# A change to a kernel

A Trainium2 kernel in raw Bass. Each change is traced through the code before it is run; then its result is given, and at the end why.

## The inputs

From the reference program:

~~~python
D_MODEL = 1024
BATCH = 1
SEQ = 1024
DEPTH = 1
DEC_BATCH = 8
DEC_SEQ = 16
PAST_LEN = 256
CHUNK = 64
HEAD_DIM = 64
ATTN_SCALE = HEAD_DIM ** -0.5
NEG_INF = -1e30
EPS = 1e-6
A_HEADS = 8
A_WIDTH = A_HEADS * HEAD_DIM
A_BACK_CHUNKS = 8
A_PAST = A_BACK_CHUNKS * CHUNK
A_BAND = (A_BACK_CHUNKS + 1) * CHUNK
REL_CLIP = 256
REL_SIZE = (CHUNK - 1) + REL_CLIP + 1
B_HEADS = 8
B_KV_HEADS = 2
B_GROUP = B_HEADS // B_KV_HEADS
B_WIDTH = B_HEADS * HEAD_DIM
B_KV_WIDTH = B_KV_HEADS * HEAD_DIM
B_WINDOW = 128
B_BACK_CHUNKS = B_WINDOW // CHUNK
B_PAST = B_BACK_CHUNKS * CHUNK
B_BAND = (B_BACK_CHUNKS + 1) * CHUNK
MIX_WIDTH = A_WIDTH + B_WIDTH
IN_WIDTH = 3 * A_WIDTH + B_WIDTH + 2 * B_KV_WIDTH
PEER_HEADS = 8
N_KEYS = 128
N_EXPERTS = N_KEYS * N_KEYS
PEER_TOPK = 16
D_KEY = 256
D_HALF = D_KEY // 2
PEER_BLOCK = 128
kernel_name = "hymba_chunk_band_swa_peer_stream_step"
_drawn_inputs = setup_inputs
def setup_inputs(seed: int = 0) -> dict:
    key = jax.random.key(seed)
    ks = jax.random.split(key, 20)
    f32 = jnp.float32
    la = min(A_PAST, PAST_LEN)
    lb = min(B_WINDOW, PAST_LEN)
    def nrm(k, shape, scale):
        return jax.random.normal(k, shape, f32) * scale
    return {
        "x_prompt": nrm(ks[0], (BATCH, SEQ, D_MODEL), 1.0),
        "x_sample": nrm(ks[1], (DEC_BATCH, DEC_SEQ, D_MODEL), 1.0),
        "cache_a_k": nrm(ks[2], (DEPTH, DEC_BATCH, la, A_HEADS, HEAD_DIM), 1.0),
        "cache_a_v": nrm(ks[3], (DEPTH, DEC_BATCH, la, A_HEADS, HEAD_DIM), 1.0),
        "cache_b_k": nrm(ks[4], (DEPTH, DEC_BATCH, lb, B_KV_HEADS, HEAD_DIM), 1.0),
        "cache_b_v": nrm(ks[5], (DEPTH, DEC_BATCH, lb, B_KV_HEADS, HEAD_DIM), 1.0),
        "norm1_g": 1.0 + nrm(ks[6], (DEPTH, D_MODEL), 0.02),
        "w_in": nrm(ks[7], (DEPTH, D_MODEL, IN_WIDTH), D_MODEL ** -0.5),
        "rel_bias": nrm(ks[8], (DEPTH, A_HEADS, REL_SIZE), 0.1),
        "sinks": nrm(ks[9], (DEPTH, B_HEADS), 0.5),
        "out_norm_a_g": 1.0 + nrm(ks[10], (DEPTH, A_WIDTH), 0.02),
        "out_norm_b_g": 1.0 + nrm(ks[11], (DEPTH, B_WIDTH), 0.02),
        "w_out": nrm(ks[12], (DEPTH, MIX_WIDTH, D_MODEL), MIX_WIDTH ** -0.5),
        "norm2_g": 1.0 + nrm(ks[13], (DEPTH, D_MODEL), 0.02),
        "w_query": nrm(ks[14], (DEPTH, D_MODEL, PEER_HEADS * D_KEY), D_MODEL ** -0.5),
        "sub_keys": nrm(ks[15], (DEPTH, PEER_HEADS, 2, N_KEYS, D_HALF), D_HALF ** -0.5),
        "expert_u": nrm(ks[16], (DEPTH, N_EXPERTS, D_MODEL), D_MODEL ** -0.5),
        "expert_v": nrm(ks[17], (DEPTH, N_EXPERTS, D_MODEL), PEER_HEADS ** -0.5),
        "norm_f_g": 1.0 + nrm(ks[18], (D_MODEL,), 0.02),
    }
def setup_inputs(seed=0):
    import zlib
    import numpy as np
    out = dict(_drawn_inputs(seed))
    spreads = {}
    factors = {'out_norm_a_g': 9.629, 'out_norm_b_g': 9.61, 'norm2_g': 8.95, 'norm_f_g': 8.414}
    for name, (base, spread) in spreads.items():
        noise = np.random.default_rng([zlib.crc32(name.encode()), seed]).standard_normal(out[name].shape)
        drawn = base * np.exp(spread * noise) if base else spread * noise
        out[name] = __import__('jax').numpy.asarray(drawn.astype(out[name].dtype))
    for name, factor in factors.items():
        out[name] = (out[name] * factor).astype(out[name].dtype)
    return out
~~~

## The kernel

This version passes the check below. Parts that the changes do not touch are left out, as marked.

~~~python
import concourse.bass as bass
from concourse import mybir
from concourse.alu_op_type import AluOpType as ALU
from contextlib import ExitStack
F32 = mybir.dt.float32
U32 = mybir.dt.uint32
BF16 = mybir.dt.bfloat16
ACT = mybir.ActivationFunctionType
AX_X = mybir.AxisListType.X
P = 128
D = 1024
KD = D // P
HD = 64
H = 8
AW = H * HD
NT_PROMPT = 8
NT = 9
W_IN = 3 * AW + AW + 4 * HD
A_BLK = 5
A_KEYS = A_BLK * P
B_KEYS = 2 * P
STREAMS = 8
FR = 16
CA = 256
CB = 128
EPS = 1e-6
SCALE = HD ** -0.5
NEG = -1e30
LOWEST = -3.0e38
NKEYS = 128
TOPK = 16
ROWS = [TOPK // (i + 1) for i in range(TOPK)]
CAND = sum(ROWS)
SLOTS = H * TOPK
RING = 10
QSP = 2
FOURS = SLOTS // 4
COLLECT_AT, SQUARES_AT, FINISH_AT = 1, 4, 5
PE_ORDER = [("x2T",)] + [s for k in range(4) for s in [("q", k, l) for l in range(4)] + [("keys", k)]] + [("turn",)]
PE_AT = {1: [("x2T",)], 27: [("turn",)]}
ACT_AT = {0: [("norm",)], 2: [("x2T",)], 26: [("gates",)], 28: [("turned",)]}
for k in range(4):
    PE_AT[2 + 5 * k] = [("q", k, 0), ("q", k, 1)]
    PE_AT[3 + 5 * k] = [("q", k, 2), ("q", k, 3)]
    PE_AT[4 + 5 * k] = [("keys", k)]
    ACT_AT[4 + 5 * k] = [("q", k)]
    ACT_AT[5 + 5 * k] = [("keys", k)]
ACT_ORDER = [s for f in sorted(ACT_AT) for s in ACT_AT[f]]
SELECT_AT, SELECT_FOURS = 5, 21
STEP_LENGTH = {"halves": 4, "sums": 6, "best": 3, "experts": 6}
SELECTION = []
# ... lines 52 to 54 left out
DVE_AT = {0: [("norm",)], 1: [("split",)]}
select_length = sum(STEP_LENGTH[s[0]] for s in SELECTION)
before = 0
# ... lines 58 to 63 left out
DVE_ORDER = [s for f in sorted(DVE_AT) for s in DVE_AT[f]]
ARENA = 56000
V_RING, VB_RING = 6, 3
Z_IN = 3 * AW + P
BLOCKS = (0, 1, 3, 4, 2)
PIECES = range(7)
PIECE_AT = {m: m for m in PIECES}
OUT_ORDER = ((1, 0, 2), (1, 1, 3), (0, 0, 6), (0, 1, 7))
S_A, S_B = slice(0, CA + FR), slice(CA + 2 * FR, CA + 3 * FR + CB)
S_KEYS = S_B.stop
class Chain:
    def __init__(self, eng, sem):
        self.eng, self.sem, self.n = eng, sem, 0
    def restart(self):
        self.settle()
        self.eng.sem_clear(self.sem)
        self.n = 0
    def mark(self, ins):
        ins.then_inc(self.sem, 1)
        self.n += 1
    def pass_on(self):
        self.eng.sem_inc(self.sem, 1)
        self.n += 1
        self.settle()
    def settle(self):
        self.eng.wait_ge(self.sem, self.n)
# ... lines 90 to 102 left out
def build(nc, ins, outs):
# ... lines 104 to 106 left out
    h_dram = nc.dram_tensor("h_scratch", (NT * P, D), F32, kind="Internal").ap()
    ctx = ExitStack()
    with ctx:
        def sem(name):
            return ctx.enter_context(nc.semaphore(name))
        PS = ctx.enter_context(nc.psum_tensor("PS", [P, 8, 512], F32))
        ident_t = ctx.enter_context(nc.sbuf_tensor("ident", [P, P], F32))
        ident = ident_t[:, :]
        eps = ctx.enter_context(nc.sbuf_tensor("eps", [P, 1], F32))[:, :]
        arena_t = ctx.enter_context(nc.sbuf_tensor("arena", [P, ARENA], F32))
# ... lines 117 to 119 left out
        def carve(*shape):
            n = 1
            for s in shape:
                n *= s
            v = arena_t[:, top[0]:top[0] + n]
            top[0] += n
            assert top[0] <= ARENA, top[0]
            if len(shape) == 2:
                v = v.rearrange("p (a b) -> p a b", a=shape[0])
            return v
# ... lines 130 to 173 left out
        PT, OA, OB, OB_SAMPLE, SSQ, UNIT = 4, 6, 2, 7, 5, 7
# ... lines 175 to 227 left out
        def a_blocks(t):
            return min(t + 1, A_BLK)
        def b_blocks(t):
            return min(t + 1, 2)
        def has_own(t, m):
            return m < 4 and a_blocks(t) == A_BLK
        def owns(pair):
            return sum(has_own(q // 8, q % 8) for q in range(pair + 1))
        def width(t, m):
            return P * (a_blocks(t) if m < 4 else b_blocks(t))
        def flat(bank):
            return PS[:, bank:bank + 2, :].rearrange("p a b -> p (a b)")
        with nc.Block() as block:
            @block.sync
            def _(sp):
# ... lines 243 to 245 left out
                for c in BLOCKS:
                    cols = slice(512 * c, min(512 * c + 512, W_IN))
                    sp.dma_start(w_in_sb[:, :, cols], w_v[:, :, cols]).then_inc(w_in_in[c], 16)
                sp.dma_start(x_sb[1], x_prompt[P:2 * P, :]).then_inc(x_in[1], 16)
# ... lines 250 to 256 left out
                def store_kv(t):
                    sp.wait_ge(z_ready, 5 * t + 5)
                    sample = t == NT_PROMPT
                    rows = slice(0, P) if sample else slice((t - 4) * P, (t - 3) * P)
                    sp.dma_start((ak_s if sample else ak_p)[rows, :], z[:, AW:2 * AW]).then_inc(kv_stored, 16)
                    sp.dma_start((av_s if sample else av_p)[rows, :], v_ring[t % V_RING]).then_inc(kv_stored, 16)
                    if t >= NT_PROMPT - 1:
                        sp.dma_start(bk_s if sample else bk_p, z[:, 3 * AW:Z_IN]).then_inc(kv_stored, 16)
                        sp.dma_start(bv_s if sample else bv_p, vb_ring[t % VB_RING]).then_inc(kv_stored, 16)
                def store_h(t):
                    sp.wait_ge(h_ready, 4 * t + 4)
                    sp.dma_start(h_dram[t * P:(t + 1) * P, :], x_sb[t % 3]).then_inc(h_stored, 16)
                    sp.wait_ge(h_stored, 16 * t + 16)
                def load_keys(b):
                    q = cache_k_in[b % 2]
                    sp.dma_start(ckT_sb[b % 2].rearrange("p a b -> p (a b)"), ckT[b * P:(b + 1) * P, :]).then_inc(q, 16)
                    sp.dma_start(ckbT_sb[b % 2], ckbT[b * P:(b + 1) * P, :]).then_inc(q, 16)
                def load_values(b):
                    q, fr = cache_v_in[b % 2], slice(b * FR, (b + 1) * FR)
                    sp.dma_start(cv_sb[b % 2], cv[b * CA:(b + 1) * CA, :].rearrange("(a p) c -> p a c", p=P)).then_inc(q, 16)
                    sp.dma_start(cvb_sb[b % 2], cvb[b * P:(b + 1) * P, :]).then_inc(q, 16)
                    sp.dma_start(vnew_sb[b % 2][0:FR, :], av_s[fr, :]).then_inc(q, 16)
                    sp.dma_start(vnew_sb[b % 2][32:32 + FR, 0:P], bv_s[fr, :]).then_inc(q, 16)
# ... lines 280 to 304 left out
            @block.gpsimd
            def _(pool):
                ch = Chain(pool, pool_chain)
                ch.mark(pool.memset(ident, 0.0))
                ch.settle()
                pool.memset(eps, EPS).then_inc(ident_ready, 1)
                pool.wait_ge(ident_ready, 1)
                pool.affine_select(out=ident, in_=ident, compare_op=ALU.not_equal, fill=1.0, base=0,
                                   pattern=[[-1, P]], channel_multiplier=1).then_inc(ident_ready, 1)
                pool.wait_ge(ident_ready, 2)
                pool.memset(ones, 1.0).then_inc(masks, 1)
                pool.wait_ge(masks, 1)
                pool.memset(qT[:, KD * P:KD * P + FR], 0.0).then_inc(masks, 1)
                pool.wait_ge(masks, 2)
                pool.wait_ge(const_in, 16 * 5)
                pool.memset(bias_a_sb[0:64, :, A_KEYS - 64:A_KEYS], NEG).then_inc(masks, 1)
                pool.wait_ge(masks, 3)
                pool.memset(bias_a_sb[64:P, :, 0:64], NEG).then_inc(masks, 1)
                pool.wait_ge(masks, 4)
            @block.scalar
            def _(act):
                def norm(t):
                    act.wait_ge(x_in[t % 3], 16 * (t // 3) + 16)
                    if t >= 2:
                        act.wait_ge(ssq_psum, t - 1)
                    if t:
                        act.wait_ge(xT_psum, 2 * t)
                    act.activation(xn_flat, x_sb[t % 3], ACT.Square, accum_out=ss[:, 0:1]).then_inc(ss_ready, 1)
                    act.wait_ge(ss_ready, t + 1)
                    act.activation(rstd[:, 0:1], ss[:, 0:1], ACT.Sqrt, bias=eps, scale=1.0 / D).then_inc(rms_ready, 1)
                def piece(t, k):
                    if k < 2:
# ... lines 337 to 351 left out
                def queries(t):
                    for i, (bank, half) in enumerate(((0, 0), (PT, 1))):
                        act.wait_ge(qkT_psum, 4 * t + 2 * i + 1)
                        act.mul(qT[:, 4 * P * half:4 * P * (half + 1)], PS[:, bank, :], SCALE).then_inc(qT_ready, 1)
                def exps(t, m):
                    w = width(t, m)
                    for h in range(2):
                        c = 2 * m + h
                        act.wait_ge(nm_ready, 8 * t + m + 1)
                        act.activation(sc[2 * (m % 2) + h][:, 0:w], sc[2 * (m % 2) + h][:, 0:w], ACT.Exp,
                                       bias=nm[:, c:c + 1], accum_out=den[:, c:c + 1]).then_inc(e_ready, 1)
                    if m >= 4:
                        act.wait_ge(sd_ready, 4 * t + m - 3)
                        act.activation(es[:, 2 * m - 8:2 * m - 6], sd[:, 2 * m - 8:2 * m - 6], ACT.Exp).then_inc(es_ready, 1)
                def evacuate(t, m):
                    w = min(width(t, m), 4 * P)
                    for h in range(2):
                        act.wait_ge(pT_psum, 16 * t + 2 * m + h + 1)
                        act.wait_ge(o_psum, 8 * t + m)
                        act.copy(pT[:, h, 0:w // P, :].rearrange("p a b -> p (a b)"), PS[:, PT + h, 0:w]).then_inc(pT_ready, 1)
                def evacuate_own(t, m):
                    act.wait_ge(own_psum, owns(8 * t + m))
                    act.copy(pT[:, :, A_BLK - 1, :], PS[:, PT, 0:2 * P].rearrange("p (a b) -> p a b", a=2))\
                       .then_inc(own_ready, 1)
                def output(t, g, bank):
                    if t < NT_PROMPT:
                        act.wait_ge(o_psum, 8 * t + 4 + 4 * g)
                        act.wait_ge(xT_psum, 2 * t + 4)
                    else:
                        act.wait_ge(do_psum, STREAMS)
                    if t:
                        act.wait_ge(wo_psum, 4 * t)
                    half = slice(4 * g, 4 * g + 4)
                    act.copy(oT[:, half, :].rearrange("p a b -> p (a b)"), PS[:, bank, :]).then_inc(oT_ready, 1)
                    act.wait_ge(oT_ready, 2 * t + g + 1)
                    act.activation(xn[:, half, :], oT[:, half, :], ACT.Square).then_inc(sq_ready, 1)
                def out_rms(t):
                    act.wait_ge(sso_ready, t + 1)
                    act.activation(rstd[:, 1:3], ss[:, 1:3], ACT.Sqrt, bias=eps, scale=1.0 / AW).then_inc(rmso_ready, 1)
                act.wait_ge(ident_ready, 2)
                norm(0)
# ... lines 393 to 413 left out
                def stream(b):
                    for r in range(2):
                        s = sc[2 * (b % 2) + r]
                        for g, cols in enumerate((S_A, S_B)):
                            c = 4 * (b % 2) + 2 * g + r
                            act.wait_ge(dnm_ready, b + 1)
                            act.activation(s[:, cols], s[:, cols], ACT.Exp, bias=nm[:, c:c + 1],
                                           accum_out=den[:, c:c + 1]).then_inc(de_ready, 1)
                    p = 2 * (b % 2)
                    act.wait_ge(dsd_ready, b + 1)
                    act.activation(es[:, p:p + 2], sd[:, p:p + 2], ACT.Exp).then_inc(des_ready, 1)
                def stream_turned(b):
                    for r in range(2):
                        act.wait_ge(dpT_psum, 2 * b + r + 1)
                        if b:
                            act.wait_ge(do_psum, b)
                        act.copy(pT[:, r, 0:3, :].rearrange("p a b -> p (a b)"), PS[:, PT + r, 0:3 * P]).then_inc(dpT_ready, 1)
                        act.copy(pT[0:48, r, 3, :], PS[0:48, PT + r, 3 * P:4 * P]).then_inc(dpT_ready, 1)
# ... lines 432 to 440 left out
            def _(dve):
                ch = Chain(dve, dve_chain)
                def norm(t):
                    dve.wait_ge(rms_ready, t + 1)
                    invert_rms(dve, ch, rstd[:, 0:1], ss[:, 0:1], newton[:, :, 0:1], D)
                    dve.tensor_scalar(xn_flat, x_sb[t % 3], rstd[:, 0:1], None, ALU.mult).then_inc(xn_ready, 1)
                def piece(t, k):
                    if k < 2:
                        dve.wait_ge(xT_psum, 2 * t + k + 1)
                        dve.tensor_tensor(xT[:, 4 * k:4 * k + 4, :], PS[:, UNIT, :].rearrange("p (b c) -> p b c", c=P),
                                          g1_sb[:, 4 * k:4 * k + 4].unsqueeze(2).broadcast_to([P, 4, P]),
                                          ALU.mult).then_inc(xT_ready, 1)
                def keys(t):
                    slot = slice(t % NT_PROMPT * P, (t % NT_PROMPT + 1) * P)
                    dve.wait_ge(qkT_psum, 4 * t + 2)
                    dve.tensor_copy(k_all[:, :, slot], PS[:, 1, :].rearrange("p (a b) -> p a b", a=4)).then_inc(kT_ready, 1)
                    dve.wait_ge(qkT_psum, 4 * t + 4)
                    dve.tensor_copy(kb_all[:, slot], PS[:, SSQ, 0:P]).then_inc(kT_ready, 1)
                def out_rms(t):
                    dve.wait_ge(ssq_psum, t + 1)
                    dve.tensor_copy(ss[:, 1:3], PS[:, SSQ, 2 * P:2 * P + 2]).then_inc(sso_ready, 1)
                    dve.wait_ge(rmso_ready, t + 1)
                    invert_rms(dve, ch, rstd[:, 1:3], ss[:, 1:3], newton, AW)
                def residual(t, i):
                    group, half, bank = OUT_ORDER[i]
                    cols = slice(512 * half, 512 * half + 512)
                    dve.wait_ge(wo_psum, 4 * t + i + 1)
                    if i >= 2:
                        dve.wait_ge(h_ready, 4 * t + 2)
                    dve.scalar_tensor_tensor(out=x_sb[t % 3][:, cols], in0=PS[:, bank, :], scalar=rstd[:, 1 + group:2 + group],
                                             in1=x_sb[t % 3][:, cols], op0=ALU.mult, op1=ALU.add).then_inc(h_ready, 1)
                def reduce(t, m):
                    pair, w = 8 * t + m, width(t, m)
                    dve.wait_ge(s_psum, pair + 1)
                    for h in range(2):
                        c = 2 * m + h
                        if pair >= 2:
                            dve.wait_ge(pT_psum, 2 * (pair - 2) + h + 1)
                            if has_own((pair - 2) // 8, (pair - 2) % 8):
                                dve.wait_ge(own_psum, owns(pair - 2))
                        if m < 4:
                            s, bias, floor = flat(2 * h)[:, 0:w], bias_a_sb[:, c, A_KEYS - w:A_KEYS], LOWEST
# ... lines 483 to 485 left out
                        dve.tensor_tensor_reduce(sc[2 * (m % 2) + h][:, 0:w], s, bias, 1.0, floor, ALU.add, ALU.max,
                                                 m_sb[:, c:c + 1]).then_inc(s_read, 1)
                    dve.wait_ge(s_read, 2 * pair + 2)
                    dve.tensor_scalar(nm[:, 2 * m:2 * m + 2], m_sb[:, 2 * m:2 * m + 2], -1.0, None, ALU.mult)\
                       .then_inc(nm_ready, 1)
                    if m >= 4:
                        dve.wait_ge(nm_ready, pair + 1)
                        dve.tensor_tensor(sd[:, 2 * m - 8:2 * m - 6], nm[:, 2 * m:2 * m + 2],
                                          sink_sb[:, 2 * m - 8:2 * m - 6], ALU.add).then_inc(sd_ready, 1)
                def normalise(t, m):
                    w, pair = width(t, m), slice(2 * m, 2 * m + 2)
                    dve.wait_ge(e_ready, 2 * (8 * t + m) + 2)
                    if m >= 4:
                        dve.wait_ge(es_ready, 4 * t + m - 3)
                        ch.mark(dve.tensor_tensor(den[:, pair], den[:, pair], es[:, 2 * m - 8:2 * m - 6], ALU.add))
                        ch.settle()
                    ch.mark(dve.reciprocal(rcp[:, pair], den[:, pair]))
                    ch.settle()
                    for h in range(2):
                        s = sc[2 * (m % 2) + h][:, 0:w]
                        dve.tensor_scalar(s, s, rcp[:, 2 * m + h:2 * m + h + 1], None, ALU.mult).then_inc(p_ready, 1)
# ... lines 507 to 579 left out
            def _(pe):
                def tr(bank, k, src):
                    return pe.transpose(PS[:, bank, k * P:(k + 1) * P], src, ident)
# ... lines 583 to 606 left out
                def turn_qk(t):
                    pe.wait_ge(z_ready, 5 * t + 4)
                    if t:
                        pe.wait_ge(s_read, 16 * t)
                        pe.wait_ge(pT_ready, 16 * t)
                    for bank, z0 in ((0, 0), (1, AW), (PT, 2 * AW)):
                        for k in range(4):
                            mm = tr(bank, k, z[:, z0 + k * P:z0 + (k + 1) * P])
                        mm.then_inc(qkT_psum, 1)
                    if t:
                        out_squares(t - 1)
                    tr(SSQ, 0, z[:, 3 * AW:Z_IN]).then_inc(qkT_psum, 1)
                def out_squares(t):
                    for g in range(2):
                        pe.wait_ge(sq_ready, 2 * t + g + 1)
                        for k in range(4):
                            mm = pe.matmul(PS[:, SSQ, 2 * P + g:2 * P + g + 1], xn[:, 4 * g + k, :], ones,
                                           start=(k == 0), stop=(k == 3))
                    mm.then_inc(ssq_psum, 1)
                def scores(t, m):
# ... lines 627 to 635 left out
                    for at in range(0, w, 4 * P):
                        n = min(w - at, 4 * P)
                        for h in range(2):
                            rows = slice(64 * h, 64 * h + 64)
                            keys = k_all[rows, m, k0 + at:k0 + at + n] if m < 4 else kb_all[rows, k0:k0 + n]
                            bank = 2 * h + at // (4 * P) if m < 4 else h
                            mm = pe.matmul(PS[:, bank, 0:n], qT[rows, m * P:(m + 1) * P], keys, start=True, stop=True)
                    mm.then_inc(s_psum, 1)
                def turn(t, m):
                    pair = 8 * t + m
                    if m == 0 and t:
                        pe.wait_ge(sso_ready, t)
                    if pair and has_own((pair - 1) // 8, (pair - 1) % 8):
                        pe.wait_ge(own_ready, owns(pair - 1))
                    for h in range(2):
                        pe.wait_ge(p_ready, 2 * pair + h + 1)
                        if pair:
                            pe.wait_ge(pT_ready, 2 * pair + h - 1)
                        for k in range(min(width(t, m) // P, 4)):
                            mm = tr(PT + h, k, sc[2 * (m % 2) + h][:, k * P:(k + 1) * P])
                        mm.then_inc(pT_psum, 1)
                def turn_own(t, m):
                    pe.wait_ge(pT_ready, 2 * (8 * t + m) + 1)
                    for h in range(2):
                        mm = tr(PT, h, sc[2 * (m % 2) + h][:, 4 * P:A_KEYS])
                    mm.then_inc(own_psum, 1)
                def weigh(t, m):
                    pair, n = 8 * t + m, width(t, m) // P
                    pe.wait_ge(pT_ready, 2 * pair + 2)
                    if has_own(t, m):
                        pe.wait_ge(own_ready, owns(pair))
                    if m == 0:
                        pe.wait_ge(z_ready, 5 * t + 5)
                        if t:
                            pe.wait_ge(h_ready, 4 * t - 1)
                    for k in range(n):
                        for h in range(2):
                            if m < 4:
                                v = v_ring[(t + 1 - n + k) % V_RING][:, (2 * m + h) * HD:(2 * m + h + 1) * HD]
                                out = PS[64 * h:64 * h + 64, OA, m * P:(m + 1) * P]
                            else:
                                v = vb_ring[(t + 1 - n + k) % VB_RING][:, h * HD:(h + 1) * HD]
                                out = PS[64 * h:64 * h + 64, OB, (m - 4) * P:(m - 3) * P]
                            mm = pe.matmul(out, v, pT[:, h, k, :], start=(k == 0), stop=(k == n - 1))
                    mm.then_inc(o_psum, 1)
                def out_project(t, i):
                    group, half, bank = OUT_ORDER[i]
                    pe.wait_ge(oT_ready, 2 * t + 2)
                    if t == 0:
                        pe.wait_ge(gw_ready, KD)
                    if bank == UNIT and t < NT_PROMPT:
                        pe.wait_ge(z_ready, 5 * t + 10)
                    for k in range(4 * group, 4 * group + 4):
                        mm = pe.matmul(PS[:, bank, :], oT[:, k, :], w_out_sb[:, k, 512 * half:512 * half + 512],
                                       start=(k % 4 == 0), stop=(k % 4 == 3))
                    mm.then_inc(wo_psum, 1)
                def stream_scores(b):
# ... lines 693 to 701 left out
                    if b == 1:
                        pe.wait_ge(h_ready, 4 * NT_PROMPT - 2)
                    fr = slice(b * FR, (b + 1) * FR)
                    for c0, n, rhs, chunk in ((0, CA, lambda rows, j: ckT_sb[p][rows, j, :], 0),
                                              (CA, FR, lambda rows, j: k_all[rows, j, fr], 0),
                                              (CA + 2 * FR, FR, lambda rows, j: kb_all[rows, fr], 4),
                                              (CA + 3 * FR, CB, lambda rows, j: ckbT_sb[p][rows, :], 4)):
                        for j in range(4):
                            for r in range(2):
                                rows, q0 = slice(64 * r, 64 * r + 64), (chunk + j) * P + b * FR
                                mm = pe.matmul(PS[32 * j:32 * j + 32, 2 * p + r, c0:c0 + n], qT[rows, q0:q0 + 2 * FR],
                                               rhs(rows, j), start=True, stop=True)
                    mm.then_inc(ds_psum, 1)
                def stream_turn(b):
                    pe.wait_ge(dp_ready, 4 * b + 4)
                    if b:
                        pe.wait_ge(dpT_ready, 4 * b)
                    else:
                        pe.wait_ge(sso_ready, NT_PROMPT)
                    for r in range(2):
                        s = sc[2 * (b % 2) + r]
                        for i, c0 in enumerate((0, P, CA + 3 * FR)):
                            tr(PT + r, i, s[:, c0:c0 + P])
                        pe.transpose(PS[0:48, PT + r, 3 * P:4 * P], s[:, CA:CA + 48], ident).then_inc(dpT_psum, 1)
                def stream_values(b):
# ... lines 727 to 731 left out
                    for j in range(4):
                        at = slice(j * P + b * FR, j * P + b * FR + FR)
                        for i in range(3):
                            for r in range(2):
                                head = slice((2 * j + r) * HD, (2 * j + r + 1) * HD)
                                v = cv_sb[p][:, i, head] if i < 2 else vnew_sb[p][0:FR, head]
                                w = pT[:, r, i, 32 * j:32 * j + FR] if i < 2 else pT[0:FR, r, 3, 32 * j:32 * j + FR]
                                pe.matmul(PS[64 * r:64 * r + 64, OA, at], v, w, start=(i == 0), stop=(i == 2))
                    for i in range(2):
                        for r in range(2):
                            head = slice(r * HD, (r + 1) * HD)
                            out = PS[64 * r:64 * r + 64, OB_SAMPLE, :].rearrange("p (g t) -> p g t", g=4)[:, :, b * FR:b * FR + FR]
                            rows = slice(0, P) if i == 0 else slice(32, 32 + FR)
                            v = cvb_sb[p][:, head] if i == 0 else vnew_sb[p][rows, head]
                            w = pT[rows, r, 2 + i, :].rearrange("p (g t) -> p g t", g=4)[:, :, 0:FR]
# ... lines 747 to 753 left out
                for t in range(NT_PROMPT):
                    for m in range(8):
                        if m < 7:
                            scores(t, m + 1)
                        if m:
                            weigh(t, m - 1)
                        turn(t, m)
                        if m in PIECE_AT:
                            piece(t + 1, PIECE_AT[m])
                        if has_own(t, m):
                            turn_own(t, m)
                    weigh(t, 7)
                    pe.wait_ge(masks, 4)
                    turn_qk(t + 1)
# ... lines 768 to 782 left out
        top[0] = shared_top
        uv = [carve(2 * D) for _ in range(RING)]
        x3 = [carve(2 * D).bitcast(BF16).rearrange("p (g c) -> p g c", g=4) for _ in range(2)]
        x2 = carve(D)
# ... lines 787 to 809 left out
        expert_T = [carve(SLOTS).bitcast(U32) for _ in range(2)]
        gate_T = [carve(SLOTS) for _ in range(2)]
        gden = carve(H)
        a_dot = [carve(4) for _ in range(2)]
        a_gelu = [carve(4) for _ in range(2)]
        wz = [carve(4, 63) for _ in range(2)]
        pick = carve(16).bitcast(BF16)
        ss2 = carve(2)
        rstd2 = carve(2)
        newton2 = carve(2, 1)
        ACC, Q_BANK, K_BANK = 0, 6, 7
# ... lines 821 to 839 left out
        g_shift = sem("g_shift")
        g_exp = sem("g_exp")
        eidx_ready = sem("eidx_ready")
        gate_ready = sem("gate_ready")
        turn_psum = sem("turn_psum")
        gate_T_ready = sem("gate_T_ready")
        routed = sem("routed")
        uv_in = [sem(f"uv_in{s}") for s in range(RING)]
        xb_ready = sem("xb_ready")
        dots_ready = sem("dots_ready")
        gelu_ready = sem("gelu_ready")
        wgt_ready = sem("wgt_ready")
        four_used = sem("four_used")
        acc_free = sem("acc_free")
        ssf_ready = sem("ssf_ready")
        rmsf_ready = sem("rmsf_ready")
        y_ready = sem("y_ready")
        y_stored = sem("y_stored")
        def xb(n):
            b = 2 + 2 * (n % 2)
            return PS[:, b:b + 2, :].rearrange("p a b -> p (a b)")
        with nc.Block() as block:
            @block.sync
            def _(sp):
                sp.dma_start(hb[0], h_dram[0:P, :]).then_inc(h_in[0], 16)
                sp.dma_start(g2_bc, g2[0:1, :].broadcast_to([P, D])).then_inc(bc_in, 16)
                sp.dma_start(gf_bc, gf[0:1, :].broadcast_to([P, D])).then_inc(bc_in, 16)
                for t in range(1, 3):
                    sp.dma_start(hb[t], h_dram[t * P:(t + 1) * P, :]).then_inc(h_in[t], 16)
                def spread(t):
                    sp.wait_ge(split_ready, 3 * t + 3)
                    if t >= 2:
                        sp.wait_ge(xb_ready, SLOTS * (t - 1))
                    for c in range(3):
                        for g in range(4):
                            sp.dma_start(x3[t % 2][32 * c:32 * c + 32, g, :], parts3[c][32 * g:32 * g + 32, :])\
                              .then_inc(x3_in[t % 2], 16)
                def store(t):
                    sp.wait_ge(y_ready, t + 1)
                    sp.dma_start(y_p[t * P:(t + 1) * P, :] if t < NT_PROMPT else y_s, hb[t % 3]).then_inc(y_stored, 16)
                spread(0)
                for t in range(NT):
                    if t + 1 < NT:
                        spread(t + 1)
                    if t >= 1:
                        store(t - 1)
                        if t + 2 < NT:
                            sp.wait_ge(y_stored, 16 * t)
                            sp.dma_start(hb[(t + 2) % 3], h_dram[(t + 2) * P:(t + 3) * P, :])\
                              .then_inc(h_in[(t + 2) % 3], 16)
                store(NT - 1)
                sp.wait_ge(y_stored, 16 * NT)
            @block.gpsimd
            def _(pool):
                ch = Chain(pool, pool_b)
                pool.iota(rank, pattern=[[1, CAND]], base=0, channel_multiplier=0,
                          allow_small_or_imprecise_dtypes=True).then_inc(rank_ready, 1)
                pool.wait_ge(rank_ready, 1)
                ch.mark(pool.memset(pick, 0.0))
                ch.settle()
                for i, z in enumerate(wz):
                    pool.memset(z, 0.0).then_inc(zeros_ready, 1)
                    pool.wait_ge(zeros_ready, i + 1)
                for c in range(3):
                    if c:
                        pool.wait_ge(pick_ready, c)
                    rows = slice(32 * c, 32 * c + 32)
                    pool.affine_select(out=pick[rows, :], in_=pick[rows, :], compare_op=ALU.not_equal, fill=1.0,
                                       base=0, pattern=[[-1, 32]], channel_multiplier=1).then_inc(pick_ready, 1)
                pool.wait_ge(pick_ready, 3)
                for t in range(NT):
                    pool.wait_ge(routed, t + 1)
                    for o in range(SLOTS):
                        n = t * SLOTS + o
                        tok = 32 * (o % 4) + o // 4
                        r = n % RING
                        if n >= RING and (n - RING) % 4 == 0:
                            pool.wait_ge(four_used, (n - RING) // 4 + 1)
                        pool.indirect_dma_start(
                            out=uv[r], out_offset=None, in_=experts,
                            in_offset=bass.IndirectOffsetOnAxis(ap=expert_T[t % 2][:, tok:tok + 1], axis=0))\
                            .then_inc(uv_in[r], 16)
            @block.scalar
            def _(act):
                def route(t, step, k=0):
                    p = t % 2
                    if step == "norm":
                        act.wait_ge(h_in[t % 3], 16 * (t // 3) + 16)
                        act.activation(x2, hb[t % 3], ACT.Square, accum_out=ss2[:, 0:1]).then_inc(ss2_ready, 1)
                        act.wait_ge(ss2_ready, t + 1)
                        act.activation(rstd2[:, 0:1], ss2[:, 0:1], ACT.Sqrt, bias=eps, scale=1.0 / D)\
                           .then_inc(rms2_ready, 1)
                    if step == "x2T":
                        act.wait_ge(x2T_psum, t + 1)
                        act.copy(x2T.rearrange("p a b -> p (a b)"),
                                 PS[:, Q_BANK:K_BANK + 1, :].rearrange("p a b -> p (a b)")).then_inc(x2T_ready, 1)
                    if step == "q":
                        act.wait_ge(q_psum, 4 * t + k + 1)
                        act.copy(qT2.rearrange("p a b -> p (a b)"), PS[:, Q_BANK, :]).then_inc(q_ready, 1)
                    if step == "keys":
                        act.wait_ge(key_psum, 4 * t + k + 1)
                        if k == 0:
                            act.wait_ge(split_ready, 3 * t + 3)
                        if 4 * t + k >= 2:
                            act.wait_ge(halves_done, 4 * t + k - 1)
                        at = 4 * (k % 2)
                        act.copy(s_sb[:, at:at + 4, :].rearrange("p a b -> p (a b)"), PS[:, K_BANK, :])\
                           .then_inc(key_ready, 1)
                    if step == "gates":
                        act.wait_ge(g_shift, t + 1)
                        act.activation(gate, gate, ACT.Exp).then_inc(g_exp, 1)
                    if step == "turned":
                        act.wait_ge(turn_psum, 2 * t + 2)
                        act.copy(gate_T[p], PS[:, K_BANK, 0:P]).then_inc(gate_T_ready, 1)
                        act.wait_ge(gate_T_ready, t + 1)
                def squares(t):
                    act.wait_ge(acc_free, t + 1)
                    act.wait_ge(split_ready, 3 * min(t + 3, NT))
                    act.wait_ge(x2T_psum, min(t + 3, NT))
                    act.activation(x2, hb[t % 3], ACT.Square, accum_out=ss2[:, 1:2]).then_inc(ssf_ready, 1)
                    act.wait_ge(ssf_ready, t + 1)
                    act.activation(rstd2[:, 1:2], ss2[:, 1:2], ACT.Sqrt, bias=eps, scale=1.0 / D)\
                       .then_inc(rmsf_ready, 1)
                act.wait_ge(zeros_ready, 2)
                for step, *k in ACT_ORDER:
                    route(0, step, *k)
                for t in range(NT):
                    for f in range(FOURS):
                        if t + 1 < NT:
                            for step, *k in ACT_AT.get(f, ()):
                                route(t + 1, step, *k)
                        if t and f == SQUARES_AT:
                            squares(t - 1)
                        n = t * FOURS + f
                        act.wait_ge(dots_ready, 4 * n + 4)
                        act.activation(a_gelu[n % 2], a_dot[n % 2], ACT.Gelu).then_inc(gelu_ready, 1)
                        act.wait_ge(gelu_ready, n + 1)
                        if n >= 2:
                            act.wait_ge(four_used, n - 1)
                        for g in range(4):
                            tok = 32 * g + f
                            act.activation(wz[n % 2][:, g, 31:32], a_gelu[n % 2][:, g:g + 1], ACT.Copy,
                                           scale=gate_T[t % 2][:, tok:tok + 1]).then_inc(wgt_ready, 1)
                squares(NT - 1)
            @block.vector
            def _(dve):
                ch = Chain(dve, chain_b)
                def dot(t, o):
                    n = t * SLOTS + o
                    r = n % RING
                    dve.wait_ge(xb_ready, n + 1)
                    dve.wait_ge(uv_in[r], 16 * (n // RING + 1))
                    if n >= 8 and n % 4 == 0:
                        dve.wait_ge(gelu_ready, n // 4 - 1)
                    dve.tensor_tensor_reduce(uv[r][:, 0:D], uv[r][:, 0:D], xb(n), 1.0, 0.0, ALU.mult, ALU.add,
                                             a_dot[(n // 4) % 2][:, n % 4:n % 4 + 1]).then_inc(dots_ready, 1)
                def top16(values, left, src, idx):
                    ch.mark(dve.max(values[:, 0:8], src))
                    ch.settle()
                    ch.mark(dve.match_replace(left, values[:, 0:8], src, LOWEST))
                    ch.mark(dve.max_index(idx[:, 0:8], values[:, 0:8], src))
                    ch.settle()
                    ch.mark(dve.max(values[:, 8:16], left))
                    ch.settle()
                    ch.mark(dve.max_index(idx[:, 8:16], values[:, 8:16], left))
                def route(t, step, k=0, h=0):
                    p = t % 2
                    hs = slice(QSP * k, QSP * (k + 1))
                    if step == "norm":
                        dve.wait_ge(rms2_ready, t + 1)
# ... lines 1010 to 1031 left out
                    if step == "sums":
# ... lines 1033 to 1041 left out
                        for i, w in enumerate(ROWS):
                            if w == 1 and i and ROWS[i - 1] == 1:
                                continue
                            m = ROWS.count(1) if w == 1 else 1
# ... lines 1046 to 1078 left out
                        dve.wait_ge(g_exp, t + 1)
                        ch.mark(dve.tensor_reduce(gden, g3, AX_X, ALU.add))
                        ch.settle()
                        ch.mark(dve.reciprocal(gden, gden))
                        ch.settle()
                        dve.tensor_tensor(g3, g3, gden.unsqueeze(2).broadcast_to([P, H, TOPK]), ALU.mult)\
                           .then_inc(gate_ready, 1)
                        ch.restart()
                    if step == "turned":
                        dve.wait_ge(turn_psum, 2 * t + 1)
                        dve.tensor_copy(expert_T[p], PS[:, Q_BANK, 0:P]).then_inc(routed, 1)
                def collect(t):
                    dve.wait_ge(four_used, FOURS * (t + 1))
                    dve.tensor_tensor(hb[t % 3], PS[:, ACC:ACC + 2, :].rearrange("p a b -> p (a b)"), hb[t % 3], ALU.add)\
                       .then_inc(acc_free, 1)
                def finish(t):
                    dve.wait_ge(rmsf_ready, t + 1)
                    invert_rms(dve, ch, rstd2[:, 1:2], ss2[:, 1:2], newton2, D)
                    ch.restart()
                    dve.scalar_tensor_tensor(out=hb[t % 3], in0=hb[t % 3], scalar=rstd2[:, 1:2], in1=gf_bc,
                                             op0=ALU.mult, op1=ALU.mult).then_inc(y_ready, 1)
                dve.wait_ge(bc_in, 32)
                dve.wait_ge(rank_ready, 1)
                for step, *k in DVE_ORDER:
                    route(0, step, *k)
                for t in range(NT):
                    for f in range(FOURS):
                        n = t * FOURS + f
                        steps = DVE_AT.get(f, ()) if t + 1 < NT else ()
                        for i in range(4):
                            dot(t, 4 * f + i)
                            if t and f == COLLECT_AT and i == 0:
                                collect(t - 1)
                            if t and f == FINISH_AT and i == 0:
                                finish(t - 1)
                        for step, *k in steps:
                            route(t + 1, step, *k)
                collect(NT - 1)
                finish(NT - 1)
            @block.tensor
            def _(pe):
                def spread_x(n):
                    t, o = n // SLOTS, n % SLOTS
                    if t >= NT:
                        return
                    if o == 0:
                        pe.wait_ge(x3_in[t % 2], 16 * 12 * (t // 2 + 1))
                    if n >= 2:
                        pe.wait_ge(dots_ready, n - 1)
                    g, j = o % 4, o // 4
                    for c in range(2):
                        mm = pe.matmul(PS[:, 2 + 2 * (n % 2) + c, :], pick[0:96, j:j + 1].broadcast_to([96, P]),
                                       x3[t % 2][0:96, g, 512 * c:512 * c + 512], start=True, stop=True)
                    mm.then_inc(xb_ready, 1)
                def weigh(n, c):
                    t, f = n // FOURS, n % FOURS
                    if c == 0:
                        pe.wait_ge(wgt_ready, 4 * n + 4)
                        if f == 0 and t:
                            pe.wait_ge(acc_free, t)
                    for g in range(4):
                        r = (4 * n + g) % RING
                        mm = pe.matmul(PS[32 * g:32 * g + 32, ACC + c, :], wz[n % 2][:, g, 31 - f:63 - f],
                                       uv[r][:, D + 512 * c:D + 512 * c + 512], start=(f == 0), stop=(f == FOURS - 1))
                    if c == 1:
                        mm.then_inc(four_used, 1)
                def route(t, step, k=0, l=0):
                    if step == "x2T":
                        pe.wait_ge(x2_ready, t + 1)
                        if t:
                            pe.wait_ge(routed, t)
                            pe.wait_ge(gate_T_ready, t)
                        for j in range(KD):
                            mm = pe.transpose(PS[:, Q_BANK + j // 4, (j % 4) * P:(j % 4 + 1) * P],
                                              x2[:, j * P:(j + 1) * P], ident)
                        mm.then_inc(x2T_psum, 1)
                    if step == "q":
                        if l == 0 and k == 0:
                            pe.wait_ge(x2T_ready, t + 1)
                        if l == 0 and k:
                            pe.wait_ge(q_ready, 4 * t + k)
                        c = (4 * k + l) * P
                        for j in range(KD):
                            mm = pe.matmul(PS[:, Q_BANK, l * P:(l + 1) * P], w_query_sb[:, j, c:c + P], x2T[:, j, :],
                                           start=(j == 0), stop=(j == KD - 1))
                        if l == 3:
                            mm.then_inc(q_psum, 1)
                    if step == "keys":
                        pe.wait_ge(q_ready, 4 * t + k + 1)
                        if k:
                            pe.wait_ge(key_ready, 4 * t + k)
                        for l in range(4):
                            mm = pe.matmul(PS[:, K_BANK, l * P:(l + 1) * P], qT2[:, l, :], subk_sb[:, 4 * k + l, :],
                                           start=True, stop=True)
                        mm.then_inc(key_psum, 1)
                    if step == "turn":
                        pe.wait_ge(eidx_ready, H * t + H)
                        pe.transpose(PS[:, Q_BANK, 0:P], eidx, ident).then_inc(turn_psum, 1)
                        pe.wait_ge(gate_ready, t + 1)
                        pe.transpose(PS[:, K_BANK, 0:P], gate, ident).then_inc(turn_psum, 1)
                pe.wait_ge(w_query_ready, 16 * (KD + 1))
                for step, *k in PE_ORDER:
                    route(0, step, *k)
                pe.wait_ge(pick_ready, 3)
                spread_x(0)
                spread_x(1)
                for t in range(NT):
                    for f in range(FOURS):
                        n = t * FOURS + f
                        steps = PE_AT.get(f, ()) if t + 1 < NT else ()
                        spread_x(4 * n + 2)
                        spread_x(4 * n + 3)
                        spread_x(4 * n + 4)
                        spread_x(4 * n + 5)
                        weigh(n, 0)
                        weigh(n, 1)
                        for step, *k in steps:
                            route(t + 1, step, *k)
def kernel(x_prompt, x_sample, cache_a_k, cache_a_v, cache_b_k, cache_b_v, norm1_g, w_in, rel_bias, sinks,
           out_norm_a_g, out_norm_b_g, w_out, norm2_g, w_query, sub_keys, expert_u, expert_v, norm_f_g):
    import numpy as np
    import concourse.bacc as bacc
    from concourse import mybir as mb
    from concourse.bass_utils import run_bass_kernel_spmd as run
    def turned_b(a):
        return a.reshape(2, 4, 64, *a.shape[1:]).swapaxes(0, 1).reshape(a.shape)
    rel = np.asarray(rel_bias)[0]
    dist = 512 + np.arange(128)[:, None] - np.arange(640)[None, :]
# ... lines 1207 to 1249 left out
    for name, a in arrays.items():
        a = np.ascontiguousarray(a)
        sent[f"in_{name}"] = a
        ins.append(nc.dram_tensor(f"in_{name}", a.shape, mb.dt.from_np(a.dtype), kind="ExternalInput").ap())
    shapes = [(1024, 1024), (128, 1024), (512, 512), (512, 512), (128, 128), (128, 128),
              (128, 512), (128, 512), (128, 128), (128, 128)]
    outs = [nc.dram_tensor(f"out_{i}", s, mb.dt.float32, kind="ExternalOutput").ap() for i, s in enumerate(shapes)]
# ... lines 1257 to 1262 left out
~~~

## The check

Each version is built for the chip and then run in the instruction-level simulator with its race detector on. The run must end, and the outputs must be finite and agree with the reference within bounds. A version can fail by a data race, a semaphore race, a deadlock, NaN or inf, wrong values, a read of memory that it has not written, or a refusal by the build. The simulator fills memory that was never written with NaN and refuses most reads of bytes that still belong to an earlier tile.

## Change 1, to the kernel above

~~~diff
--- before.py
+++ after.py
@@ -849,7 +849,7 @@
         dots_ready = sem("dots_ready")
         gelu_ready = sem("gelu_ready")
         wgt_ready = sem("wgt_ready")
-        four_used = sem("four_used")
+        two_used = sem("two_used")
         acc_free = sem("acc_free")
         ssf_ready = sem("ssf_ready")
         rmsf_ready = sem("rmsf_ready")
@@ -913,8 +913,8 @@
                         n = t * SLOTS + o
                         tok = 32 * (o % 4) + o // 4
                         r = n % RING
-                        if n >= RING and (n - RING) % 4 == 0:
-                            pool.wait_ge(four_used, (n - RING) // 4 + 1)
+                        if n >= RING and (n - RING) % 2 == 0:
+                            pool.wait_ge(two_used, (n - RING) // 2 + 1)
                         pool.indirect_dma_start(
                             out=uv[r], out_offset=None, in_=experts,
                             in_offset=bass.IndirectOffsetOnAxis(ap=expert_T[t % 2][:, tok:tok + 1], axis=0))\
@@ -971,15 +971,17 @@
                         if t and f == SQUARES_AT:
                             squares(t - 1)
                         n = t * FOURS + f
-                        act.wait_ge(dots_ready, 4 * n + 4)
-                        act.activation(a_gelu[n % 2], a_dot[n % 2], ACT.Gelu).then_inc(gelu_ready, 1)
-                        act.wait_ge(gelu_ready, n + 1)
-                        if n >= 2:
-                            act.wait_ge(four_used, n - 1)
-                        for g in range(4):
-                            tok = 32 * g + f
-                            act.activation(wz[n % 2][:, g, 31:32], a_gelu[n % 2][:, g:g + 1], ACT.Copy,
-                                           scale=gate_T[t % 2][:, tok:tok + 1]).then_inc(wgt_ready, 1)
+                        for q in range(2):
+                            pair = slice(2 * q, 2 * q + 2)
+                            act.wait_ge(dots_ready, 4 * n + 2 * q + 2)
+                            act.activation(a_gelu[n % 2][:, pair], a_dot[n % 2][:, pair], ACT.Gelu).then_inc(gelu_ready, 1)
+                            act.wait_ge(gelu_ready, 2 * n + q + 1)
+                            if n >= 2:
+                                act.wait_ge(two_used, 2 * n + q - 3)
+                            for g in range(2 * q, 2 * q + 2):
+                                tok = 32 * g + f
+                                act.activation(wz[n % 2][:, g, 31:32], a_gelu[n % 2][:, g:g + 1], ACT.Copy,
+                                               scale=gate_T[t % 2][:, tok:tok + 1]).then_inc(wgt_ready, 1)
                 squares(NT - 1)
             @block.vector
             def _(dve):
@@ -990,7 +992,7 @@
                     dve.wait_ge(xb_ready, n + 1)
                     dve.wait_ge(uv_in[r], 16 * (n // RING + 1))
                     if n >= 8 and n % 4 == 0:
-                        dve.wait_ge(gelu_ready, n // 4 - 1)
+                        dve.wait_ge(gelu_ready, 2 * (n // 4) - 2)
                     dve.tensor_tensor_reduce(uv[r][:, 0:D], uv[r][:, 0:D], xb(n), 1.0, 0.0, ALU.mult, ALU.add,
                                              a_dot[(n // 4) % 2][:, n % 4:n % 4 + 1]).then_inc(dots_ready, 1)
                 def top16(values, left, src, idx):
@@ -1088,7 +1090,7 @@
                         dve.wait_ge(turn_psum, 2 * t + 1)
                         dve.tensor_copy(expert_T[p], PS[:, Q_BANK, 0:P]).then_inc(routed, 1)
                 def collect(t):
-                    dve.wait_ge(four_used, FOURS * (t + 1))
+                    dve.wait_ge(two_used, 2 * FOURS * (t + 1))
                     dve.tensor_tensor(hb[t % 3], PS[:, ACC:ACC + 2, :].rearrange("p a b -> p (a b)"), hb[t % 3], ALU.add)\
                        .then_inc(acc_free, 1)
                 def finish(t):
@@ -1130,18 +1132,18 @@
                         mm = pe.matmul(PS[:, 2 + 2 * (n % 2) + c, :], pick[0:96, j:j + 1].broadcast_to([96, P]),
                                        x3[t % 2][0:96, g, 512 * c:512 * c + 512], start=True, stop=True)
                     mm.then_inc(xb_ready, 1)
-                def weigh(n, c):
+                def weigh_experts(n, q):
                     t, f = n // FOURS, n % FOURS
-                    if c == 0:
-                        pe.wait_ge(wgt_ready, 4 * n + 4)
+                    pe.wait_ge(wgt_ready, 4 * n + 2 * q + 2)
+                    if q == 0:
                         if f == 0 and t:
                             pe.wait_ge(acc_free, t)
-                    for g in range(4):
-                        r = (4 * n + g) % RING
-                        mm = pe.matmul(PS[32 * g:32 * g + 32, ACC + c, :], wz[n % 2][:, g, 31 - f:63 - f],
-                                       uv[r][:, D + 512 * c:D + 512 * c + 512], start=(f == 0), stop=(f == FOURS - 1))
-                    if c == 1:
-                        mm.then_inc(four_used, 1)
+                    for c in range(2):
+                        for g in range(2 * q, 2 * q + 2):
+                            r = (4 * n + g) % RING
+                            mm = pe.matmul(PS[32 * g:32 * g + 32, ACC + c, :], wz[n % 2][:, g, 31 - f:63 - f],
+                                           uv[r][:, D + 512 * c:D + 512 * c + 512], start=(f == 0), stop=(f == FOURS - 1))
+                    mm.then_inc(two_used, 1)
                 def route(t, step, k=0, l=0):
                     if step == "x2T":
                         pe.wait_ge(x2_ready, t + 1)
@@ -1188,10 +1190,10 @@
                         steps = PE_AT.get(f, ()) if t + 1 < NT else ()
                         spread_x(4 * n + 2)
                         spread_x(4 * n + 3)
+                        weigh_experts(n, 0)
                         spread_x(4 * n + 4)
                         spread_x(4 * n + 5)
-                        weigh(n, 0)
-                        weigh(n, 1)
+                        weigh_experts(n, 1)
                         for step, *k in steps:
                             route(t + 1, step, *k)
 def kernel(x_prompt, x_sample, cache_a_k, cache_a_v, cache_b_k, cache_b_v, norm1_g, w_in, rel_bias, sinks,
~~~

### Trace

1. The hunks in order.
- Hunk 1: semaphore `four_used` becomes `two_used`.
- Hunk 2 (Pool): refill of ring slot `uv[n % 10]` waits on even `n - RING` for `two_used >= (n - RING)//2 + 1`.
- Hunk 3 (ACT): Gelu split into two column pairs of `a_dot`/`a_gelu`; new counts on `dots_ready`, `gelu_ready`, `two_used`; Copies into `wz[n % 2][:, g, 31:32]`.
- Hunk 4 (DVE `dot`): `gelu_ready` count becomes `2 * (n // 4) - 2`.
- Hunk 5 (DVE `collect`): `two_used >= 2 * FOURS * (t + 1)`; reads banks 0, 1.
- Hunk 6 (PE): `weigh_experts(n, q)` covers groups g = 2q, 2q+1, both banks ACC + c, quadrant 32g; increments `two_used`.
- Hunk 7 (PE): `weigh_experts(n, 0)` moves between `spread_x(4n+3)` and `spread_x(4n+4)`.

2. Meaning of the counts, with N the four index. `two_used` has one producer, PE: after `weigh_experts(N, q)` it is 2N+q+1. The increment sits on the last matmul; the Trainium skill, "TensorE: Matmul & The Clock Gate", states that matmuls start and end in program order, so it covers all four. `gelu_ready` after Gelu (N, q) is 2N+q+1. `wgt_ready` after the Copies of (N, q) is 4N+2q+2. Totals: 9 tiles × 32 fours × 2 = 576. Every printed use of `four_used` (Pool, ACT, collect, weigh) is converted in the diff. Parts of DVE `route` are left out and are not judged. Each semaphore keeps a single incrementing engine and none is cleared, so no wait can be met by a mix of producers.

3. Pool refill: is slot `r` still read when it is overwritten? Slot n overwrites the slot of m = n-10 = 4N+g, read by `dot(m)` and by `weigh_experts(N, g//2)`, whose count is 2N + g//2 + 1 = m//2 + 1. n=10: m=0, wait 1 = weigh(0,0), covering m=0,1; n=11 is issued behind that wait. n=12: m=2, wait 2 = weigh(0,1), covering m=2,3. n=130: m=120, wait 61 = weigh(30,0). Last even n=1150: m=1140, wait 571 = weigh(285,0), slots 1140, 1141. `dot` both reads and writes `uv[r][:, 0:D]`; dots 4N..4N+2q+1 precede Gelu (N,q) by `dots_ready >= 4n+2q+2`, then the Copies by the `gelu_ready` wait, then weigh by `wgt_ready`. The chain reaches `two_used`, so the refill is ordered after both readers.

4. PE's read of `uv[r][:, D:]` after the gather: `dot` waits `uv_in[r]`, and the same chain dot → Gelu → Copy → `wgt_ready >= 4n+2q+2` covers exactly slots 4n+2q and 4n+2q+1, the ones weigh (n,q) reads.

5. `wz` write against PE read. Copy (n,q) writes `wz[n%2][:, g, 31]`, g in the pair; the earlier reader of those rows is weigh(n-2,q), count 2(n-2)+q+1 = 2n+q-3. The line `act.wait_ge(two_used, 2 * n + q - 3)` matches: n=2,q=0 gives 1; n=2,q=1 gives 2; n=287,q=1 gives 572 = weigh(285,1). Does Copy (n,1) collide with weigh(n,0) running meanwhile? Weigh(n,0) reads g=0,1, columns 31-f..62-f, inside each 63-wide row; Copy (n,1) writes rows g=2,3 at offsets 157 and 220 of 252. Disjoint bytes. Likewise Copy (n,0) against weigh(n-2,1): rows 0,1 against rows 2,3.

6. `a_dot` write against Gelu read. `dot` at slot 4N waits `gelu_ready >= 2N-2` = 2(N-2)+2, both Gelus of four N-2, same parity. Slot 8: wait 2; slot 1148: wait 572. Gelu (N,0) reads columns 0:2 while dots 4N+2, 4N+3 write columns 2, 3: separate elements, and SBUF has no bank rule.

7. `a_gelu` write against Copy read, both on ACT. Gelu (n,q) overwrites what the Copies (n-2,q) read. For n ≥ 3, iteration n-1, q=1 already waited `two_used >= 2n-4`, weigh(n-2,... ) checked: 2(n-1)+1-3 = 2n-4 means weigh(n-3,1) is 2n-4, so this covers only four n-3, and the wait for weigh(n-2,q) comes after the Gelu. The order comes by another path: Gelu (n,q) waits `dots_ready >= 4n+2q+2`; dot(4n+1) waited `xb_ready >= 4n+2`, i.e. `spread_x(4n+1)`, issued in PE iteration n-1, after weigh(n-2,0) and weigh(n-2,1), which waited `wgt_ready >= 4(n-2)+4`. The Copies of n-2 are complete before the Gelu starts.

8. Deadlock on the moved weigh. PE iteration n: `spread_x(4n+2)` needs dots ≥ 4n+1, `spread_x(4n+3)` dots ≥ 4n+2; weigh(n,0) needs ACT (n,0): dots ≥ 4n+2 and weigh(n-2,0), both earlier. `spread_x(4n+4)`, `(4n+5)` need dots 4n+2, 4n+3, whose xb is issued and whose gathers need weigh of slot 4n-7 or earlier. No cycle.

9. New position of `acc_free`. At f=0, t≥1, weigh(n,0) waits `acc_free >= t`, now before `spread_x(4n+4)`. `collect(t-1)` is issued at f=1, i=0, after `dot(t, 4)`, slot 128t+4. That dot waits `xb_ready >= 128t+5`, produced by `spread_x(4n+4)` with n=32t. In the old order that spread preceded `weigh(n, 0)`. In the new order, for t=1, n=32: PE issues spread 130, 131, so `xb_ready` = 132; then `pe.wait_ge(wgt_ready, 130)` passes, then `pe.wait_ge(acc_free, 1)`. DVE runs dots 128..131, its f=0 route steps for tile 2, then `dot(1, 4)`: `dve.wait_ge(xb_ready, 133)`. `spread_x(132)` stands behind the PE wait; `collect(0)`, the only increment of `acc_free`, stands behind the DVE wait. PE waits on DVE, DVE on PE. This corrects step 8, which omitted the f=0 wait: the cycle exists and holds on every schedule. With `COLLECT_AT` = 1, nothing issues collect earlier.

10. What runs before that point: tile 0 in full (t=0 skips the `acc_free` wait) and the first four dots of tile 1. PSUM flags: the Trainium skill, "PSUM — Partial Sum Buffer", states that a first matmul clears the bits of its bank on the quadrants it writes only. Each (bank ACC+c, quadrant g) keeps one group with `start=(f == 0)`, so the reorder changes no sum. `collect` waits 64(t+1), the last weigh of tile t. Gelu operands [128,2] fp32 in SBUF are legal for ACT; no space is added.

11. Weighing. Steps 3 to 7 close every new access with a named wait, and no race, unwritten read or build refusal appears ahead of tile 1. The cycle of step 9 is certain: PE stops at `pe.wait_ge(acc_free, t)` with t=1 and `xb_ready` at 132, DVE at `xb_ready >= 133`, and ACT, Pool and SP stall behind them. The forecast is a deadlock at the start of tile 1.

Verdict before the run: it deadlocks (chance of passing: 2 in 100).

### Result

The version deadlocked.

~~~text
DeadlockException: Deadlock detected!
simulate(): machine quiescent with 41 timeline(s) still parked — deadlock:
  core 0 I-10558: parked on SemWait { wait: SyncWait { sync_type: semaphore, id: 203, ant_name: Some("dots_ready"), wait_mode: sem_ge_imm, wait_value: Some(134), wait_reg: None }, receive_overhead_ns: 8 }
  core 0 I-15179: parked on SemWait { wait: SyncWait { sync_type: semaphore, id: 202, ant_name: Some("xb_ready"), wait_mode: sem_ge_imm, wait_value: Some(133), wait_reg: None }, receive_overhead_ns: 11 }
  core 0 I-22639: parked on SemWait { wait: SyncWait { sync_type: semaphore, id: 207, ant_name: Some("acc_free"), wait_mode: sem_ge_imm, wait_value: Some(1), wait_reg: None }, receive_overhead_ns: 29 }
[cut]
~~~

## Trying a fix

Step 9 found it: PE is parked at `acc_free` 1, DVE at `xb_ready` 133 and ACT, one four on, at `dots_ready` 134 (list cut). `collect` must precede `dot(t, 4)`. `COLLECT_AT` 0 supplies that and keeps the moved `weigh_experts(n, 0)`.

~~~diff
--- before.py
+++ after.py
@@ -36,5 +36,5 @@
 QSP = 2
 FOURS = SLOTS // 4
-COLLECT_AT, SQUARES_AT, FINISH_AT = 1, 4, 5
+COLLECT_AT, SQUARES_AT, FINISH_AT = 0, 4, 5
 PE_ORDER = [("x2T",)] + [s for k in range(4) for s in [("q", k, l) for l in range(4)] + [("keys", k)]] + [("turn",)]
 PE_AT = {1: [("x2T",)], 27: [("turn",)]}
~~~

`collect(t - 1)` now follows `dot(t, 0)`, whose `spread_x` PE issues in the previous four. Its `two_used` count of 64t needs only tile t-1's weighs, fed by dots already done, so `acc_free` can rise before PE waits. `squares` and `finish` keep their places, and `collect` touches another `hb` slot than the next tile's norm. What remains is a race hidden behind the deadlock, or a left-out use of `COLLECT_AT`; both seem unlikely. Chance of passing: 91 in 100.

The patched version passed the check.

The run confirms that collecting after `dot(t, 0)` breaks the cycle; the patched version was not run on a chip. This cures the fault and keeps the split and the move. It gives up an overlap: DVE waits for the old tile's last weighing before dots 1 to 4 of the new tile. "`collect` must precede `dot(t, 4)`" holds only while PE keeps the new order; `weigh_experts(n, 0)` at f=0 could move back instead.

## Why change 1 failed

The rule comes from the code: a wait must not stand, in its engine's stream, ahead of an instruction that its own increment depends on. Before the change `spread_x(4 * n + 4)` preceded `weigh(n, 0)`, so `collect` could follow `dot(t, 4)` safely. A chip would hang too: the Trainium skill, "Debugging Trainium Hangs", names unsatisfiable semaphore waits as a cause of hangs.

The trace in hindsight. Step 9 decided it, and its numbers recount. Step 8's "No cycle" is false at f=0, t≥1, as step 9 corrected. Step 10's "tile 0 in full" is false: its 32 fours run, but `collect(0)`, `squares(0)`, `finish(0)` and `store(0)` do not. Step 9 took DVE past its partly left-out f=0 `route` step; the parked wait on `xb_ready` confirms that. The patched version keeps the counts of steps 3 to 7, and it passed with the race detector on. No second fault showed.

To carry over. When a call that contains a wait is moved earlier in an engine's stream, including a wait taken only at a tile boundary, find the instruction that gives the increment and list the waits ahead of it on its own engine. None of them may need, directly or through other engines, an instruction that now stands behind the moved wait.
